# A change to a kernel

A Trainium2 kernel in raw Bass. Each change is traced through the code before it is run; then its result is given, and at the end why.

## The inputs

From the reference program:

~~~python
D_MODEL = 1024
BATCH = 1
SEQ = 1024
DEPTH = 2
GDN_HEADS = 4
GDN_HEAD_DIM = 128
GDN_WIDTH = GDN_HEADS * GDN_HEAD_DIM
GDN_CHUNK = 64
SHORT_CONV = 4
SSD_HEADS = 8
SSD_HEAD_DIM = 64
SSD_WIDTH = SSD_HEADS * SSD_HEAD_DIM
SSD_GROUPS = 2
SSD_STATE = 128
SSD_CHUNK = 64
SSD_XBC = SSD_WIDTH + 2 * SSD_GROUPS * SSD_STATE
HY_SPLITS = (GDN_WIDTH, GDN_WIDTH, GDN_WIDTH, GDN_WIDTH, GDN_HEADS, GDN_HEADS, SSD_WIDTH, SSD_XBC, SSD_HEADS)
HY_IN = sum(HY_SPLITS)
HY_OUT = GDN_WIDTH + SSD_WIDTH
NSA_HEADS = 16
NSA_KV_GROUPS = 2
NSA_HEAD_DIM = 64
NSA_KV = NSA_KV_GROUPS * NSA_HEAD_DIM
CMP_BLOCK = 32
CMP_STRIDE = 16
CMP_HIDDEN = 256
SEL_BLOCK = 64
SEL_TOPK = 6
WINDOW = 512
Q_BLOCK = 64
NSA_SPLITS = (NSA_HEADS * NSA_HEAD_DIM,) + (NSA_KV,) * 6 + (3 * NSA_HEADS,)
NSA_IN = sum(NSA_SPLITS)
NSA_OUT = NSA_HEADS * NSA_HEAD_DIM
D_FF = 256 * ((8 * D_MODEL // 3 + 255) // 256)
FFN_CONV = 3
EPS = 1e-6
SEL_FORCE = 1e9
kernel_name = 'hybrid_gdn_ssd_nsa_convffn'
~~~

The reference program's inputs, by name, type and shape:

~~~text
x: float32 [1, 1024, 1024]
norm_mix: float32 [2, 1024]
norm_ffn: float32 [2, 1024]
norm_final: float32 [1024]
hy_w_in: float32 [1, 1024, 3600]
gdn_conv: float32 [1, 4, 1536]
gdn_a_log: float32 [1, 4]
gdn_dt_bias: float32 [1, 4]
gdn_norm: float32 [1, 128]
ssd_conv: float32 [1, 4, 1024]
ssd_conv_bias: float32 [1, 1024]
ssd_a_log: float32 [1, 8]
ssd_dt_bias: float32 [1, 8]
ssd_d: float32 [1, 8]
ssd_norm: float32 [1, 512]
hy_w_out: float32 [1, 1024, 1024]
nsa_w_in: float32 [1, 1024, 1840]
cmp_pos_k: float32 [1, 32, 64]
cmp_w1_k: float32 [1, 2048, 256]
cmp_w2_k: float32 [1, 256, 64]
cmp_pos_v: float32 [1, 32, 64]
cmp_w1_v: float32 [1, 2048, 256]
cmp_w2_v: float32 [1, 256, 64]
nsa_w_out: float32 [1, 1024, 1024]
ffn_w_up: float32 [2, 1024, 5632]
ffn_conv: float32 [2, 3, 5632]
ffn_conv_bias: float32 [2, 5632]
ffn_w_down: float32 [2, 2816, 1024]
~~~

## The kernel

This version passes the check below. Parts that the changes do not touch are left out, as marked.

~~~python
import concourse.bass as bass
from concourse import mybir
from contextlib import ExitStack
UPTO = 99
def hybrid_nsa_program(nc, x, norm_mix, norm_ffn, norm_final, hy_w_in, gdn_conv, gdn_a_log, gdn_dt_bias,
                       gdn_norm, ssd_conv, ssd_conv_bias, ssd_a_log, ssd_dt_bias, ssd_d, ssd_norm, hy_w_out,
                       nsa_w_in, cmp_pos_k, cmp_w1_k, cmp_w2_k, cmp_pos_v, cmp_w1_v, cmp_w2_v, nsa_w_out,
                       ffn_w_up, ffn_conv, ffn_conv_bias, ffn_w_down, out):
    f32, f32r, i32 = mybir.dt.float32, mybir.dt.float32r, mybir.dt.int32
    ALU, ACT, AX = mybir.AluOpType, mybir.ActivationFunctionType, mybir.AxisListType
    P = 128
    SEQ, DM = x.shape[1], x.shape[2]
    MT = DM // P
    TT = SEQ // P
    HALF = 512
    EPS = 1e-6
    GH, SH = 4, 8
    NH = GH + SH
    DFF = ffn_w_down.shape[1]
    FT = DFF // P
    GROUPS = [(0, 8), (8, 7), (15, 7)]
    H16, DH, JH, NG = 16, 64, 8, 2
    NC = (SEQ - 32) // 16 + 1
    NB = SEQ // 64
    BIG = 1e30
    C_MIX, C_FFN, C_FIN, C_GCONV, C_SCONV, C_SBIAS = 0, 2 * MT, 4 * MT, 5 * MT, 5 * MT + 48, 5 * MT + 80
    C_FCONV = 128
    C_FBIAS = C_FCONV + 6 * 2 * FT
    C_SNORM = C_FBIAS + 4 * FT
    C_GNORM = C_SNORM + 4
    C_POS = 512
    U_QKV, U_ZA, U_XBC, U_ZB, U_HOUT = 0, 12, 16, 24, 28
    U_FFN = [36, 126]
    U_NSA, U_NOUT = 104, 118
    ctx = ExitStack()
    with ctx:
        def sb(name, shape, dt=f32):
            return ctx.enter_context(nc.sbuf_tensor(name, shape, dt))
        def sem(name):
            return ctx.enter_context(nc.semaphore(name))
        with nc.sbuf_tensor("YH", [P, MT, SEQ], f32r) as YH, nc.sbuf_tensor("YL", [P, MT, SEQ], f32r) as YL:
            pass
        Z = sb("Z", [P, 2 * MT, SEQ])
        H = sb("H", [P, MT, SEQ])
        HT = H[:, :, :].rearrange("p m (a n) -> p (m a) n", a=2)
        WR = sb("WR", [P, 2, MT, P])
        WH = sb("WH", [P, 2, MT, P], f32r)
        WL = sb("WL", [P, 2, MT, P], f32r)
        with nc.sbuf_tensor("MH", [P, 8, SEQ], f32r) as MH, nc.sbuf_tensor("ML", [P, 8, SEQ], f32r) as ML:
            pass
        X = sb("X", [P, 19, SEQ])
        XF = X[:, :, :].rearrange("p m n -> p (m n)")
        PTF = sb("PTF", [P, C_POS + 32])
        IDENT, ONES = sb("IDENT", [P, P]), sb("ONES", [P, P])
        UT = sb("UT", [P, P])
        GWH, GWL = sb("GWH", [P, MT, 48], f32r), sb("GWL", [P, MT, 48], f32r)
        ALOG, DTB, DSK = sb("ALOG", [P, NH]), sb("DTB", [P, NH]), sb("DSK", [P, 4])
        EPSC = sb("EPSC", [P, 2])
        SM = sb("SM", [P, 12, 96])
        SMF = SM[:, :, :].rearrange("p k n -> p (k n)")
        GATE = SMF[:, 384:768].rearrange("p (c n) -> p c n", c=TT)
        BB = SMF[:, 0:2 * TT * NB].rearrange("p (i b) -> p i b", b=NB)
        W2K = SMF[:, 768:1024].rearrange("p (f n) -> p f n", f=2)
        W2V = SMF[:, 1024:1152].rearrange("p (f n) -> p f n", f=2)
        SLOPE = sb("SLOPE", [P, H16])
        STAT = sb("STAT", [P, 3, 8])
        QSC = sb("QSC", [P, MT])
        CST = sb("CST", [P, 2, 3, JH])
        ZF = Z[:, :, :].rearrange("p m n -> p (m n)")
        KS2, KW2 = (14, 15), (16, 17)
        W1 = [ZF[:, i * 4096:(i + 1) * 4096].rearrange("p (l n) -> p l n", l=16) for i in range(2)]
        KV2 = [Z[:, 8 + 2 * i:10 + 2 * i, :] for i in range(2)]
        BLK = [ZF[:, (12 + 2 * i) * SEQ:(12 + 2 * i) * SEQ + 16 * NG * NC].rearrange("p (l g n) -> p l g n", l=16, g=NG)
               for i in range(2)]
        H1 = X[:, 9, 0:4 * NG * NC].rearrange("p (f n) -> p f n", f=4)
        KCM = X[:, 18, 0:NG * NC].rearrange("p (g n) -> p g n", g=NG)
        VCM = X[0:NC, 18, 128:256].rearrange("p (g n) -> p g n", g=NG)
        NDC = X[:, 18, 256:256 + TT * NC].rearrange("p (c n) -> p c n", c=TT)
        TRI = X[:, 18, 760:760 + NB * NB].rearrange("p (i j) -> p i j", i=NB)
        NDW, NDB = ZF[:, 0:640], ZF[:, 2944:2944 + SEQ]
        IMPP = ZF[:, 640:640 + 16 * 65].rearrange("p (i n) -> p i n", i=16)
        VI, MUL, ADD = [ZF[:, 1680 + i * 128:1808 + i * 128].rearrange("p (c b) -> p c b", c=TT) for i in range(3)]
        IMP = ZF[:, 2064:2320].rearrange("p (i b) -> p i b", b=NB)
        SELB = [ZF[:, 640 + i * 9 * P:640 + (i + 1) * 9 * P] for i in range(2)]
        PTR = [ZF[:, (4 + 2 * i) * SEQ:(6 + 2 * i) * SEQ] for i in range(2)]
        RGT, REQ = [PTR[i][:, 1280:1280 + 512].rearrange("p (c i j) -> p c i j", c=2, i=NB) for i in range(2)]
        CPN = PTR[0][:, 1280:1280 + JH * NC].rearrange("p (h n) -> p h n", h=JH)
        SR = [X[:, 8, :], X[:, 9, :], X[:, 10, :], X[:, 12, :]]
        OACC = Z[:, 8:16, :]
        VS, VW = 11, 13
        slopes = [2.0 ** (-8.0 * (h + 1) / H16) for h in range(H16)]
        OPENING = JH // 2
        cmp_order = [(2, g * JH, qt) for g in range(NG) for qt in reversed(range(TT))]
        long_windows = [(1, g * JH + 2 * m, qt) for g in range(NG) for qt in (7, 6, 5, 4) for m in range(4)]
        short_windows = [(1, g * JH + 2 * m, qt) for g in range(NG) for m in range(4) for qt in (3, 0, 2, 1)]
        steps = long_windows[:OPENING] + cmp_order[:1]
        at_ = OPENING
        for i in range(NG * TT):
            n_ = 1 if 2 <= i < 2 + OPENING else 2
            steps += cmp_order[i + 1:i + 2] + long_windows[at_:at_ + n_]
            at_ += n_
        first_select = [len(steps) // 2 + 4, len(steps) + 2]
        steps += short_windows
        SELECTED = len(steps)
        couples = [(g, c, TT - 1 - c) for g in range(NG) for c in range(TT // 2)]
        steps += [(0, g * JH + 2 * m, qt) for g, qa, qb in couples for m in range(JH // 2) for qt in (qb, qa)]
        PER_COUPLE = JH
        cmp_no = [sum(1 for st in steps[:p] if st[0] == 2) for p in range(len(steps) + 1)]
        def keys_of(qt, b):
            return (0, qt + 1) if b == 0 else (max(qt - 4, 0), min(qt, 4) + 1)
        pair_groups = [0]
        for b_, h_, qt_ in steps:
            pair_groups.append(pair_groups[-1] + (2 if b_ == 2 else (2 * keys_of(qt_, b_)[1] + 3) // 4))
        def selected_bias(p):
            b, h, qt = steps[p]
            at = 0 if qt < TT // 2 else TT - 1 - qt + 1
            return SELB[((p - SELECTED) // PER_COUPLE) % 2][:, at * P:(at + qt + 1) * P]
        def scores_of(p):
            return SR[(2 * p) % 4][:, 0:JH * NC].rearrange("p (h n) -> p h n", h=JH)
        MHF, MLF = [t[:, :, :].rearrange("p m n -> p (m n)") for t in (MH, ML)]
        LV = X[:, 18, 0:7 * P].rearrange("p (l n) -> p l n", l=7)
        LT = X[:, 18, 7 * P:8 * P]
        GWR = SMF[:, 0:MT * 48].rearrange("p (k n) -> p k n", k=MT)
        XI = SMF[:, 9 * 96:9 * 96 + 2 * P].rearrange("p (a n) -> p a n", a=2).bitcast(i32)
        PS = ctx.enter_context(nc.psum_tensor("PS", [P, 8, HALF], f32))
        PSF = PS[:, :, :].rearrange("p b n -> p (b n)")
        def ps_pair(a):
            return PSF[:, (4 + 2 * a) * HALF:(6 + 2 * a) * HALF]
        def X2(ap, k):
            return ap[:, k * SEQ:(k + 1) * SEQ]
        def out_tile(k):
            return 8 + k
        def gemm_ps(slot):
            return PSF[:, slot * 1024:slot * 1024 + 1024]
        xt_scratch = nc.dram_tensor("xt_scratch", [P, MT * SEQ], f32).ap()
# ... lines 136 to 157 left out
        (f_tap, f_tap2, f_silu, f_mid, f_hi, f_lo, h_chain) = [sem("ffn_" + n) for n in "tap tap2 silu mid hi lo h_chain".split()]
        (n_half, v_t, v_sb, k2_loaded, w1_loaded, w2_loaded, blk_ready, h1_ready, h1_sb, kv_ready, kv_sb, slopes_ready,
         ndc_ready, c_sub, c_mul, imp_c, gate_e, gate_ready,
         bb_ready) = [sem("nsa_" + n) for n in (
             "half v_t v_sb k2_loaded w1_loaded w2_loaded blk_ready h1_ready h1_sb kv_ready kv_sb slopes_ready "
             "ndc_ready c_sub c_mul imp_c gate_e gate_ready "
             "bb_ready").split()]
        (y_ready2, wb_ready, selb_ready, sc_ready, neg_ready, p_ready, tr_done, pt_sb, pv_done, o_used,
         ot_ready, ot_hi, fin_ready, ft_ready, fout_sb, out_stored) = [sem("att_" + n) for n in (
             "y_ready2 wb_ready selb_ready sc_ready neg_ready p_ready tr_done pt_sb pv_done o_used "
             "ot_ready ot_hi fin_ready ft_ready fout_sb out_stored").split()]
        def small(k, heads=NH):
            return SM[:, k, 0:TT * heads].rearrange("p (c h) -> p c h", c=TT)
        BETA, GAM, EGT, EL, EGL, DTT, GG = (small(k) for k in range(7))
        T0_, T1_, T2_, T3_ = (small(k) for k in range(7, 11))
        BEG = small(11, GH)
        GP = X[:, 17, 0:TT * 16].rearrange("p (c n) -> p c n", c=TT)
        def chunk(c):
            return slice(c * P, (c + 1) * P)
        def heads4(ap):
            return ap.rearrange("p (h n) -> p h n", h=4)
        def heads8(ap):
            return ap.rearrange("p (h n) -> p h n", h=8)
        def head(ap, h):
            return ap[:, h * P:(h + 1) * P]
        A_, DT_, EG_, BM_, M_, MT_, KBG_ = [], [], [], [], [], [], []
        QKT_, KD_, VB_, QD_ = [], [], [], []
# ... lines 185 to 196 left out
        U_, S_ = X[:, 16, 0:512], X[:, 16, 512:1024]
        def lv(pair, l, p):
            return 12 * pair + 2 * (l - 1) + p + 1
        def lm(pair, l, p):
            return 10 * pair + 2 * (l - 1) + p + 1
        def lb(pair, l, p):
            return 14 * pair + 2 * l + p + 1
        HF = H[:, :, :].rearrange("p m n -> p (m n)")
        W8_, EG8_ = [HF[:, 0:1024], HF[:, 1024:2048]], [HF[:, 2048:3072], HF[:, 3072:4096]]
        XD_ = [HT[:, 8], HT[:, 9]]
        XE_ = [HT[:, 10], HT[:, 11]]
        BT_ = [HT[:, 12], HT[:, 13]]
        HS_, HD_ = HT[:, 14], HT[:, 15]
# ... lines 210 to 234 left out
        def _(sp):
# ... lines 236 to 240 left out
            def load(n, slot, src):
                if not isinstance(n, int) or n >= 2:
                    sp.wait_ge(w_split, n - 1)
                sp.dma_start(WR[:, slot, 0:src.shape[1], :], src).then_inc(w_loaded[slot], 16)
            def columns(n0, w, col0, count):
                for u in range(count):
                    load(n0 + u, u % 2, w[:, :, col0 + u * P:col0 + (u + 1) * P])
# ... lines 248 to 278 left out
            if UPTO >= 4:
# ... lines 280 to 285 left out
                for dst, src in ((KS2, 10), (KW2, 12)):
                    for g, part in enumerate((lower, upper)):
                        for half in (lower, upper):
                            sp.dma_start(X[half, dst[g], :], X[part, src, :]).then_inc(k2_loaded, 16)
                sp.wait_ge(gp_ready, 2)
                for i in range(2):
                    for g, part in enumerate((lower, upper)):
                        sp.dma_start(KV2[i][lower, g, :], X[part, 8 + i, :]).then_inc(k2_loaded, 16)
                        sp.dma_start(KV2[i][upper, g, 0:SEQ - 1], X[part, 8 + i, 1:SEQ]).then_inc(k2_loaded, 16)
                for i, w1 in enumerate((cmp_w1_k, cmp_w1_v)):
                    sp.dma_start(W1[i], w1[0].rearrange("(l p) n -> p l n", p=P)).then_inc(w1_loaded, 16)
# ... lines 297 to 313 left out
        def _(pool):
            n_chain = [0]
            def link(ins):
                n_chain[0] += 1
                ins.then_inc(pool_chain, 1)
                pool.wait_ge(pool_chain, n_chain[0])
            link(pool.memset(IDENT[:, :], 0.0))
            pool.affine_select(out=IDENT[:, :], in_=IDENT[:, :], compare_op=ALU.not_equal, fill=1.0, base=0,
                               pattern=[[-1, P]], channel_multiplier=1).then_inc(consts, 1)
            link(pool.memset(ONES[:, :], 1.0))
            pool.affine_select(out=UT[:, :], in_=ONES[:, :], compare_op=ALU.is_ge, fill=0.0, base=0,
                               pattern=[[1, P]], channel_multiplier=-1).then_inc(consts, 1)
            pool.iota(XI[:, 0, :], pattern=[[1, P]], base=0, channel_multiplier=0).then_inc(ij_ready, 1)
            pool.iota(XI[:, 1, :], pattern=[[0, P]], base=0, channel_multiplier=1).then_inc(ij_ready, 1)
            def split(n, slot, k, loads):
                pool.wait_ge(w_loaded[slot], loads)
                if not isinstance(n, int) or n >= 2:
                    pool.wait_ge(gemm_done, n - 1)
                pool.tensor_tensor(WH[:, slot, 0:k, :], WR[:, slot, 0:k, :], ONES[:, :].unsqueeze(1).broadcast_to([P, k, P]),
                                   ALU.mult).then_inc(w_hi, 1)
                pool.wait_ge(w_hi, n + 1)
                pool.tensor_tensor(WL[:, slot, 0:k, :], WR[:, slot, 0:k, :], WH[:, slot, 0:k, :].bitcast(f32),
                                   ALU.subtract).then_inc(w_split, 1)
            def splits(n0, count, k=MT):
                for n in range(n0, n0 + count):
                    split(n, n % 2, k, 16 * (n // 2 + 1))
            def loop_splits(n0, pairs, k):
                with pool.Fori(0, pairs) as j:
                    for s in range(2):
                        split(j * 2 + (n0 + s), s, k, j * 16 + 16 * (n0 // 2 + 1))
            def gate_split(loads, count):
                pool.wait_ge(gw_loaded, loads)
                link(pool.tensor_copy(GWH[:, :, 0:count], GWR[:, :, 0:count]))
                pool.tensor_tensor(GWL[:, :, 0:count], GWR[:, :, 0:count], GWH[:, :, 0:count].bitcast(f32),
                                   ALU.subtract).then_inc(gw_split, 1)
            def y_lower(r, y0):
                for m in range(MT):
                    pool.wait_ge(yh_ready, r * MT + m + 1)
                    pool.tensor_tensor(YL[:, m, :], X[:, 17 + m % 2, :], YH[:, m, :].bitcast(f32),
                                       ALU.subtract).then_inc(y_ready, 1)
# ... lines 354 to 359 left out
            def prep(c):
                p = c % 2
                pool.wait_ge(dec_ready, 2 * c + 1)
                pool.tensor_tensor(heads4(A_[p]), heads4(A_[p]), LT.unsqueeze(1).broadcast_to([P, GH, P]),
                                   ALU.mult).then_inc(dmask, 1)
                pool.wait_ge(dec_ready, 2 * c + 2)
                pool.tensor_tensor(heads4(DT_[p]), heads4(DT_[p]), UT[:, :].unsqueeze(1).broadcast_to([P, GH, P]),
                                   ALU.mult).then_inc(tmask, 1)
                pool.wait_ge(eg_ready, c + 1)
                if c >= 2:
                    pool.wait_ge(o_ready, c - 1)
                pool.tensor_tensor(heads4(QD_[p]), qv[:, :, chunk(c)], heads4(EG_[p]), ALU.mult).then_inc(qd_ready, 1)
# ... lines 372 to 396 left out
                pool.tensor_tensor(heads8(W8), heads8(W8), UT[:, :].unsqueeze(1).broadcast_to([P, SH, P]),
                                   ALU.mult).then_inc(sdt_mask, 1)
                pool.wait_ge(seg_ready, c + 1)
                for g in range(2):
                    eg = heads4(EG8[:, g * 512:(g + 1) * 512])
                    pool.tensor_tensor(eg, eg, X[:, 6 + g, chunk(c)].unsqueeze(1).broadcast_to([P, 4, P]),
                                       ALU.mult).then_inc(ce_ready, 1)
                pool.wait_ge(xd_ready, c + 1)
                if c >= 2:
                    pool.wait_ge(st_ready, c - 1)
                pool.tensor_tensor(heads8(XE_[c % 2]), heads8(XD_[c % 2]),
                                   EL[:, c, GH:NH].unsqueeze(2).broadcast_to([P, SH, 64]), ALU.mult).then_inc(xe_ready, 1)
                pool.wait_ge(hs_ready, c + 1)
                pool.tensor_tensor(heads8(HD_), heads8(HS_), EGL[:, c, GH:NH].unsqueeze(2).broadcast_to([P, SH, 64]),
                                   ALU.mult).then_inc(hd_ready, 1)
            splits(U_ZB + 2, 2)
            splits(U_HOUT, 2)
            for k in range(MT):
                pool.wait_ge(os_hi, k + 1)
                pool.tensor_tensor(YL[:, k, :], X[:, out_tile(k), :], YH[:, k, :].bitcast(f32), ALU.subtract).then_inc(y_ready, 1)
            splits(U_HOUT + 2, MT - 2)
            def ffn_splits(l, norm_no, y0):
                n0 = U_FFN[l]
                splits(n0, 2)
                y_lower(norm_no, y0)
                for first, count in GROUPS:
                    skip = 1 if first == 0 else 0
                    loop_splits(n0 + 2 * skip, count - skip, MT)
                    loop_splits(n0 + 2 * count, MT // 2, count)
                    n0 += 2 * count + MT
            if UPTO < 3:
                return
            ffn_splits(0, 1, 2 * MT)
            if UPTO < 4:
                return
            for h in range(H16):
                g, j = divmod(h, JH)
                at = g * JH + (j % 2) * 4 + j // 2
                ins = pool.memset(SLOPE[:, at:at + 1], slopes[h])
            ins.then_inc(slopes_ready, 1)
            for m in range(MT):
                for part in range(2):
                    pool.wait_ge(slopes_ready, 2 * m + part + 1)
                    pool.memset(QSC[64 * part:64 * part + 64, m:m + 1], DH ** -0.5 / slopes[2 * m + part]).then_inc(slopes_ready, 1)
            pool.wait_ge(slopes_ready, 1 + H16)
            splits(U_NSA, 2)
            gate_split(48, 48)
            y_lower(2, 3 * MT)
            splits(U_NSA + 2, 12)
            splits(U_NOUT, 2)
            pool.wait_ge(h1_ready, 4)
            link(pool.iota(NDC, pattern=[[-P, TT], [16, NC]], base=31, channel_multiplier=-1,
                           allow_small_or_imprecise_dtypes=True))
            link(pool.affine_select(out=NDC, in_=NDC, compare_op=ALU.is_ge, fill=-BIG, base=-31,
                                    pattern=[[P, TT], [-16, NC]], channel_multiplier=1))
            pool.iota(VI[0:64], pattern=[[-2, TT], [1, NB]], base=0, channel_multiplier=0,
                      allow_small_or_imprecise_dtypes=True).then_inc(ndc_ready, 1)
            pool.wait_ge(ndc_ready, 1)
            pool.iota(VI[64:P], pattern=[[-2, TT], [1, NB]], base=-1, channel_multiplier=0,
                      allow_small_or_imprecise_dtypes=True).then_inc(ndc_ready, 1)
            pool.wait_ge(ndc_ready, 2)
            link(pool.memset(TRI, 1.0))
            pool.affine_select(out=TRI, in_=TRI, compare_op=ALU.is_gt, fill=0.0, base=0,
                               pattern=[[1, NB], [-1, NB]], channel_multiplier=0).then_inc(ndc_ready, 1)
            link(pool.memset(IMPP, 0.0))
            pool.wait_ge(k2_loaded, 16 * 16)
            link(pool.iota(NDW, pattern=[[1, 640]], base=-512, channel_multiplier=-1, allow_small_or_imprecise_dtypes=True))
            link(pool.affine_select(out=NDW, in_=NDW, compare_op=ALU.is_ge, fill=-BIG, base=512,
                                    pattern=[[-1, 640]], channel_multiplier=1))
            pool.affine_select(out=NDW, in_=NDW, compare_op=ALU.is_gt, fill=-BIG, base=0,
                               pattern=[[1, 640]], channel_multiplier=-1).then_inc(wb_ready, 1)
            link(pool.iota(NDB, pattern=[[1, SEQ]], base=-(SEQ - P), channel_multiplier=-1, allow_small_or_imprecise_dtypes=True))
            link(pool.affine_select(out=NDB, in_=NDB, compare_op=ALU.is_ge, fill=-BIG, base=SEQ - P,
                                    pattern=[[-1, SEQ]], channel_multiplier=1))
            for p, (b, h, qt) in enumerate(steps):
                if b == 2:
                    pool.wait_ge(c_sub, cmp_no[p] + 1)
                    pool.tensor_tensor(scores_of(p), scores_of(p), SLOPE[:, h:h + JH].unsqueeze(2).broadcast_to([P, JH, NC]),
                                       ALU.mult).then_inc(c_mul, 1)
            pool.wait_ge(bb_ready, NG * TT // 2)
            for c, (g, qa, qb) in enumerate(couples):
                if c >= 2:
                    pool.wait_ge(neg_ready, 2 * (SELECTED + PER_COUPLE * (c - 1)))
                at = 0
                for qt in (qa, qb):
                    w = (qt + 1) * P
                    pool.tensor_tensor(SELB[c % 2][:, at:at + w].rearrange("p (b k) -> p b k", k=64),
                                       NDB[:, SEQ - w:SEQ].rearrange("p (b k) -> p b k", k=64),
                                       BB[:, g * TT + qt, 0:w // 64].unsqueeze(2).broadcast_to([P, w // 64, 64]),
                                       ALU.add).then_inc(selb_ready, 1)
                    at += w
            splits(U_NOUT + 2, MT - 2)
            if UPTO < 5:
                return
            ffn_splits(1, 3, 4 * MT)
        @block.scalar
        def _(act):
            n_chain = [0]
            def link(ins):
                n_chain[0] += 1
                ins.then_inc(act_chain, 1)
                act.wait_ge(act_chain, n_chain[0])
            def norm(r, n0=None):
                for m in range(MT):
                    if n0 is None:
                        act.wait_ge(xt_used if m % 2 == 0 else xt_used_odd, m // 2 + 1)
                    else:
                        act.wait_ge(psum_free, n0 + m + 1)
                    if m >= 2:
                        act.wait_ge(sq_used, r * MT + m - 1)
                    act.activation(X[:, 16 + m % 2, :], H[:, m, :], ACT.Square).then_inc(sq_ready, 1)
                act.wait_ge(ss_ready, r + 1)
                act.activation(X[:, 16, :], PSF[:, 4 * HALF:6 * HALF], ACT.Sqrt, scale=1.0 / DM, bias=EPSC[:, 0:1]).then_inc(rt_ready, 1)
            def norm_upper(r):
                for m in range(MT):
                    act.wait_ge(yf_ready, r * MT + m + 1)
                    act.activation(YH[:, m, :], X[:, 17 + m % 2, :], ACT.Copy).then_inc(yh_ready, 1)
# ... lines 514 to 518 left out
            for half in range(2):
                act.dma_start(DSK[half * 64:half * 64 + 64, :], ssd_d[0, half::2].partition_broadcast(64), allow_slow_non_contiguous=True).then_inc(vec_loaded, 16)
            for m in range(0, MT, 2):
                act.wait_ge(xt_ready, m + 1)
# ... lines 523 to 525 left out
            def conv_tap(n, tile, wcol, bcol):
                act.wait_ge(gemm_done, n + 1)
                bias = 0.0 if bcol is None else PTF[:, bcol:bcol + 1]
                act.activation(X[:, tile, :], gemm_ps(n % 2), ACT.Identity, scale=PTF[:, wcol:wcol + 1], bias=bias).then_inc(tap_ready, 1)
                act.wait_ge(psum_free, n + 1)
                act.activation(X[:, tile, :], X[:, tile, :], ACT.Silu).then_inc(conv_act, 1)
# ... lines 532 to 559 left out
            def prep(c):
                p = c % 2
                act.wait_ge(dif_ready, 2 * c + 1)
                act.activation(A_[p], A_[p], ACT.Exp, scale=-1.0).then_inc(dec_ready, 1)
                act.wait_ge(dif_ready, 2 * c + 2)
                act.activation(DT_[p], DT_[p], ACT.Exp).then_inc(dec_ready, 1)
                if c >= 2:
                    act.wait_ge(u_ready, c - 1)
                act.activation(EG_[p], PS[:, 4 + 3 * p, :], ACT.Exp).then_inc(eg_ready, 1)
# ... lines 569 to 637 left out
            def ffn(l, norm_no):
# ... lines 639 to 641 left out
                for first, count in GROUPS:
                    with act.Fori(0, count) as j:
# ... lines 644 to 651 left out
                        act.wait_ge(f_mid, j + (pairs + 1))
                        act.activation(MHF[:, bass.ds(j * SEQ, SEQ)], X[:, 16, :], ACT.Copy).then_inc(f_hi, 1)
                    n0 += 2 * count + MT
                    pairs += count
# ... lines 656 to 661 left out
            norm_upper(2)
            act.wait_ge(slopes_ready, 1 + H16)
            for u in range(14):
                n = U_NSA + u
# ... lines 666 to 672 left out
            for i in range(4):
                act.wait_ge(h1_ready, i + 1)
                act.wait_ge(k2_loaded, 16 * 16)
                act.activation(H1[:, i, :], PS[:, i, 0:NG * NC], ACT.Silu).then_inc(h1_sb, 1)
            def exp_step(p):
                b, h, qt = steps[p]
                if b == 2:
                    act.wait_ge(c_mul, cmp_no[p] + 1)
                    act.activation(scores_of(p), scores_of(p), ACT.Exp).then_inc(p_ready, 2)
                    return
                w = keys_of(qt, b)[1] * P
                for n in (2 * p, 2 * p + 1):
                    act.wait_ge(neg_ready, n + 1)
                    act.activation(SR[n % 4][:, 0:w], SR[n % 4][:, 0:w], ACT.Exp, scale=-1.0, bias=STAT[:, 0, n % 8:n % 8 + 1],
                                   accum_out=STAT[:, 1, n % 8:n % 8 + 1]).then_inc(p_ready, 1)
            def evacuate(p):
                b, h, qt = steps[p]
                tiles, rows = (JH, NC) if b == 2 else (2 * keys_of(qt, b)[1], P)
                if p >= 2:
                    act.wait_ge(pv_done, p - 1)
                for i, g in enumerate(range(pair_groups[p], pair_groups[p + 1])):
                    w = min(4, tiles - 4 * i) * P
                    act.wait_ge(tr_done, g + 1)
                    act.activation(PTR[p % 2][0:rows, i * 512:i * 512 + w], PS[0:rows, 4 + g % 2, 0:w], ACT.Copy).then_inc(pt_sb, 1)
# ... lines 697 to 714 left out
        def _(dve):
            n_chain = [0]
            def link(ins):
                n_chain[0] += 1
                ins.then_inc(dve_chain, 1)
                dve.wait_ge(dve_chain, n_chain[0])
            def norm_sums(r, m):
                if m == 0:
                    return
                dve.wait_ge(sq_ready, r * MT + m + 1)
                if m == 1:
                    dve.tensor_tensor(X[:, 18, :], X[:, 16, :], X[:, 17, :], ALU.add).then_inc(sq_used, 2)
                else:
                    ins = dve.tensor_tensor(X[:, 18, :], X[:, 18, :], X[:, 16 + m % 2, :], ALU.add)
                    ins.then_inc(sq_used, 1)
                dve.wait_ge(sq_used, r * MT + m + 1)
            def norm_apply(r, wcol, y0):
                dve.wait_ge(rt_ready, r + 1)
                link(dve.reciprocal(X[:, 16, :], X[:, 16, :]))
                for m in range(MT):
                    if m >= 2:
                        dve.wait_ge(y_ready, y0 + m - 1)
                    dve.scalar_tensor_tensor(out=X[:, 17 + m % 2, :], in0=H[:, m, :], scalar=PTF[:, wcol + m:wcol + m + 1],
                                             in1=X[:, 16, :], op0=ALU.mult, op1=ALU.mult).then_inc(yf_ready, 1)
# ... lines 739 to 751 left out
            def conv_taps(n, tile, wcol, stride):
                for d in range(1, 4):
                    if d == 1:
                        dve.wait_ge(tap_ready, conv_no[0] + 1)
                        conv_no[0] += 1
                    ins = dve.scalar_tensor_tensor(out=X[:, tile, d:], in0=gemm_ps(n % 2)[:, 0:SEQ - d],
                                                   scalar=PTF[:, wcol + (3 - d) * stride:wcol + (3 - d) * stride + 1],
                                                   in1=X[:, tile, d:], op0=ALU.mult, op1=ALU.add)
                    if d < 3:
                        link(ins)
                    else:
                        ins.then_inc(psum_free, 1)
# ... lines 764 to 895 left out
            def weights_state(c):
                dve.wait_ge(cb_ready, c + 1)
                dve.wait_ge(sdt_mask, c + 1)
                for g in range(2):
                    w = heads4(W8_[c % 2][:, g * 512:(g + 1) * 512])
                    dve.tensor_tensor(w, w, PS[:, 2, g * P:(g + 1) * P].unsqueeze(1).broadcast_to([P, 4, P]),
                                      ALU.mult).then_inc(w_ready, 1)
# ... lines 903 to 929 left out
            def residual(n0, r, last):
                for m in range(MT):
                    n = n0 + m
                    dve.wait_ge(gemm_done, n + 1)
                    dve.tensor_tensor(H[:, m, :], H[:, m, :], gemm_ps(n % 2), ALU.add).then_inc(psum_free, 1)
                    if last and m >= 1:
                        norm_sums(r, m - 1)
                if last:
                    norm_sums(r, MT - 1)
            dve.wait_ge(restored, 16)
            residual(U_HOUT, 1, UPTO > 2)
            def ffn(l, norm_no, y0, last):
# ... lines 942 to 945 left out
                for first, count in GROUPS:
                    with dve.Fori(0, count) as j:
                        for s in range(2):
                            dve.wait_ge(f_tap, j * 2 + (2 * pairs + s + 1))
                            for d in (1, 2):
                                tap = C_FCONV + l * 6 * FT + (2 - d) * 2 * FT + s * FT + first
                                dve.scalar_tensor_tensor(out=X[:, 16 + s, d:], in0=gemm_ps(s)[:, 0:SEQ - d],
                                                         scalar=PTF[:, bass.ds(j + tap, 1)], in1=X[:, 16 + s, d:],
                                                         op0=ALU.mult, op1=ALU.add).then_inc(f_tap2 if d == 1 else psum_free, 1)
# ... lines 955 to 959 left out
                        dve.wait_ge(f_hi, j + (pairs + 1))
                        dve.tensor_tensor(MLF[:, bass.ds(j * SEQ, SEQ)], X[:, 16, :], MHF[:, bass.ds(j * SEQ, SEQ)].bitcast(f32),
                                          ALU.subtract).then_inc(f_lo, 1)
                    n0 += 2 * count
                    pairs += count
                    if first + count < FT:
                        with dve.Fori(0, MT // 2) as m:
                            for s in range(2):
                                dve.wait_ge(gemm_done, m * 2 + (n0 + s + 1))
                                part = HF[:, bass.ds(m * 2 * SEQ + s * SEQ, SEQ)]
                                dve.tensor_tensor(part, part, gemm_ps(s), ALU.add).then_inc(psum_free, 1)
                        n0 += MT
# ... lines 972 to 987 left out
            dve.reciprocal(GATE, GATE).then_inc(gate_ready, 1)
            dve.wait_ge(k2_loaded, 16 * 16)
            for i in range(2):
                for g in range(NG):
                    src = bass.AP(KV2[i].tensor, KV2[i].offset + g * SEQ, [list(KV2[i].ap[0]), [2, 16], [16, NC]])
                    dve.tensor_tensor(BLK[i][:, :, g, :], src, PTF[:, C_POS + 16 * i:C_POS + 16 * i + 16].unsqueeze(2).broadcast_to([P, 16, NC]),
                                      ALU.add).then_inc(blk_ready, 1)
            dve.wait_ge(kv_ready, 1)
            dve.tensor_copy(KCM, PS[:, 4, 0:NG * NC].rearrange("p (g n) -> p g n", g=NG)).then_inc(kv_sb, 1)
            dve.tensor_copy(VCM, PS[0:NC, 5, 0:P].rearrange("p (g n) -> p g n", g=NG)).then_inc(kv_sb, 1)
            dve.wait_ge(ndc_ready, 3)
            link(dve.tensor_scalar(MUL, VI, -1.0, None, ALU.is_lt))
            link(dve.tensor_scalar(ADD, VI, -1.0, 1e9, ALU.is_ge, ALU.mult))
            link(dve.tensor_scalar(VI, VI, 0.0, -2e9, ALU.is_gt, ALU.mult))
            link(dve.tensor_tensor(ADD, ADD, VI, ALU.add))
            link(dve.memset(MUL[:, :, 0:1], 0.0))
            link(dve.memset(ADD[:, :, 0:1], 1e9))
            def cmp_front(p):
# ... lines 1006 to 1008 left out
                if p >= 2:
                    dve.wait_ge(tr_done, pair_groups[p - 1])
                    dve.wait_ge(imp_c, cmp_no[p - 1])
                dve.tensor_tensor(cs.rearrange("p (e h) n -> p e h n", e=2), PS[:, 0:4:2, 0:4 * NC].rearrange("p e (h n) -> p e h n", h=4),
                                  NDC[:, qt, :].unsqueeze(1).unsqueeze(1).broadcast_to([P, 2, 4, NC]), ALU.add).then_inc(neg_ready, 2)
                dve.wait_ge(neg_ready, 2 * p + 2)
                link(dve.tensor_reduce(out=top, in_=cs, op=ALU.max, axis=AX.X))
                link(dve.tensor_scalar(top, top, -1e20, None, ALU.max))
                dve.tensor_tensor(cs, cs, top.unsqueeze(2).broadcast_to([P, JH, NC]), ALU.subtract).then_inc(c_sub, 1)
            def cmp_back(p):
                b, h, qt = steps[p]
                cs, rs, scale = scores_of(p), CST[:, cmp_no[p] % 2, 1, :], CST[:, cmp_no[p] % 2, 2, :]
                dve.wait_ge(p_ready, 2 * p + 2)
                link(dve.tensor_reduce(out=rs, in_=cs, op=ALU.add, axis=AX.X))
                link(dve.tensor_scalar(rs, rs, 1e-30, None, ALU.max))
                link(dve.reciprocal(rs, rs))
                link(dve.tensor_tensor(scale.rearrange("p (m e) -> p e m", e=2), rs.rearrange("p (e m) -> p e m", e=2),
                                       GATE[:, qt, h:h + JH].rearrange("p (m e) -> p e m", e=2), ALU.mult))
                link(dve.tensor_tensor(CPN, cs, rs.unsqueeze(2).broadcast_to([P, JH, NC]), ALU.mult))
                dve.tensor_reduce(out=IMPP[:, (h // JH) * TT + qt, 1:1 + NC], in_=CPN.rearrange("p h n -> p n h"), op=ALU.add,
                                  axis=AX.X).then_inc(imp_c, 1)
            def cmp_out(p):
# ... lines 1031 to 1043 left out
            def cols(g, t):
                return IMPP[:, g * TT:(g + 1) * TT, t:t + 4 * NB - 3:4]
            def importance(g):
                v = IMP[:, g * TT:(g + 1) * TT, :]
                dve.wait_ge(imp_c, (g + 1) * TT)
                link(dve.tensor_tensor(v, cols(g, 1), cols(g, 2), ALU.add))
                link(dve.tensor_tensor(v, v, cols(g, 3), ALU.add))
                link(dve.scalar_tensor_tensor(out=v, in0=v, scalar=2.0, in1=cols(g, 0), op0=ALU.mult, op1=ALU.add))
                link(dve.tensor_tensor(v, v, cols(g, 4), ALU.add))
                link(dve.tensor_tensor(v, v, MUL, ALU.mult))
                link(dve.tensor_tensor(v, v, ADD, ALU.add))
            def select(k, done):
                dve.wait_ge(imp_c, done)
                v = IMP[:, 2 * k:2 * k + 2, :]
                vi, vj = v.unsqueeze(3).broadcast_to([P, 2, NB, NB]), v.unsqueeze(2).broadcast_to([P, 2, NB, NB])
                link(dve.tensor_tensor(RGT, vj, vi, ALU.is_gt))
                link(dve.tensor_tensor(REQ, vj, vi, ALU.is_equal))
                link(dve.tensor_tensor(REQ, REQ, TRI.unsqueeze(1).broadcast_to([P, 2, NB, NB]), ALU.mult))
                link(dve.tensor_tensor(RGT, RGT, REQ, ALU.add))
                link(dve.tensor_reduce(out=v, in_=RGT, op=ALU.add, axis=AX.X))
                dve.tensor_scalar(BB[:, 2 * k:2 * k + 2, :], v, 5.5, -BIG, ALU.is_ge, ALU.mult).then_inc(bb_ready, 1)
            def bias_step(p):
                b, h, qt = steps[p]
# ... lines 1067 to 1073 left out
                else:
                    dve.wait_ge(wb_ready, 1)
                    bias = NDW[:, 640 - w:640]
                for n in (2 * p, 2 * p + 1):
                    dve.wait_ge(sc_ready, n + 1)
# ... lines 1079 to 1084 left out
            def out_step(p):
# ... lines 1086 to 1092 left out
                link(dve.reciprocal(scale, STAT[:, 1, at:at + 2]))
                link(dve.tensor_tensor(scale, scale, GATE[:, qt, (1 + b) * H16 + h:(1 + b) * H16 + h + 2], ALU.mult))
                dve.wait_ge(pv_done, p + 1)
                if p >= 1:
# ... lines 1097 to 1135 left out
        def _(pe):
            def unit(n, slot, k, hi, lo, first_of=None):
                pe.wait_ge(w_split, n + 1)
                if not isinstance(n, int) or n >= 2:
                    pe.wait_ge(psum_free, n - 1)
                for i in range(k):
                    if first_of is not None:
                        pe.wait_ge(y_ready, first_of + i + 1)
                    for w, y in ((WH, hi), (WH, lo), (WL, hi)):
                        for a in range(2):
                            ins = pe.matmul(PS[:, 2 * slot + a, :], w[:, slot, i, :], y[:, i, a * HALF:(a + 1) * HALF],
                                            start=(i == 0 and w is WH and y is hi), stop=(i == k - 1 and w is WL))
                ins.then_inc(gemm_done, 1)
            def units(n0, count, first_of=None):
                for u in range(count):
                    unit(n0 + u, u % 2, MT, YH, YL, first_of if u == 0 else None)
            def norm_sum(r):
                pe.wait_ge(sq_used, (r + 1) * MT)
                for a in range(2):
                    ins = pe.matmul(PS[:, 4 + a, :], ONES[:, :], X[:, 18, a * HALF:(a + 1) * HALF], start=True, stop=True)
                ins.then_inc(ss_ready, 1)
            pe.wait_ge(consts, 3)
# ... lines 1158 to 1173 left out
            for n in range(12):
                unit(n, n % 2, MT, YH, YL, 0 if n == 0 else None)
                if 3 <= n <= 10:
# ... lines 1177 to 1180 left out
                    for a in range(2):
                        ins = pe.matmul(ps_pair(t % 2)[:, a * HALF:(a + 1) * HALF], ONES[:, :],
                                        X2(HF, t % 4)[:, a * HALF:(a + 1) * HALF], start=True, stop=True)
                    ins.then_inc(cn_ss, 1)
            def gate_columns(count, done):
                for tt in range(TT):
                    for i in range(MT):
                        for w, y in ((GWH, YH), (GWH, YL), (GWL, YH)):
                            ins = pe.matmul(PS[:, 4, tt * count:(tt + 1) * count], y[:, i, chunk(tt)], w[:, i, 0:count],
                                            start=(i == 0 and w is GWH and y is YH), stop=(i == MT - 1 and w is GWL))
                ins.then_inc(done, 1)
# ... lines 1192 to 1195 left out
            gg = GG.rearrange("p c h -> p (c h)")
            pe.matmul(PS[:, 5, 0:96], UT[:, :], gg, start=True, stop=True)
            pe.matmul(PS[:, 5, 96:192], ONES[:, :], gg, start=True, stop=True).then_inc(gam_ready, 1)
            def each(out, lhs, rhs, done):
                for h in range(GH):
                    ins = pe.matmul(head(out, h), head(lhs, h), head(rhs, h), start=True, stop=True)
                ins.then_inc(done, 1)
            def prep(c):
# ... lines 1204 to 1207 left out
                for h in range(GH):
                    ins = pe.matmul(head(PS[:, 4 + 3 * p, :], h), GG[:, c, h:h + 1].broadcast_to([P, P]), UT[:, :], start=True, stop=True)
                ins.then_inc(bc_ready, 1)
                if c >= 1:
# ... lines 1212 to 1222 left out
                for h in range(GH):
                    ins = pe.matmul(head(PS[:, 2 * p, :], h), X[:, 4 + h, cs], X[:, 4 + h, cs], start=True, stop=True)
                ins.then_inc(kk_ready, 1)
                if c >= 2:
                    pe.wait_ge(o_sb, c - 1)
                for h in range(GH):
                    ins = pe.matmul(head(PS[:, 1 + 2 * p, :], h), X[:, 4 + h, cs], X[:, h, cs], start=True, stop=True)
                ins.then_inc(qk_ready, 1)
            pe.wait_ge(psum_free, 12)
# ... lines 1232 to 1405 left out
            def head_part(h):
                return slice(64 * (h % 2), 64 * (h % 2) + 64)
# ... lines 1408 to 1496 left out
_INS = ["x", "norm_mix", "norm_ffn", "norm_final", "hy_w_in", "gdn_conv", "gdn_a_log", "gdn_dt_bias", "gdn_norm",
# ... lines 1498 to 1500 left out
_OUTS = [((1, 1024, 1024), "float32")]
def kernel(**inputs):
# ... lines 1503 to 1508 left out
    for name in _INS:
        a = _np.ascontiguousarray(inputs[name])
        arrays[f"in_{name}_dram"] = a
        args.append(nc.dram_tensor(f"in_{name}_dram", a.shape, _mybir.dt.from_np(a.dtype), kind="ExternalInput").ap())
    for i, (shape, dtype) in enumerate(_OUTS):
        dt = _mybir.dt.from_np(_np.dtype(dtype))
        args.append(nc.dram_tensor(f"out_{i}_dram", shape, dt, kind="ExternalOutput").ap())
# ... lines 1516 to 1519 left out
~~~

## The check

Each version is built for the chip and then run in the instruction-level simulator with its race detector on. The run must end, and the outputs must be finite and agree with the reference within bounds. A version can fail by a data race, a semaphore race, a deadlock, NaN or inf, wrong values, a read of memory that it has not written, or a refusal by the build. The simulator fills memory that was never written with NaN and refuses most reads of bytes that still belong to an earlier tile.

## Change 1, to the kernel above

~~~diff
--- before.py
+++ after.py
@@ -75,9 +75,9 @@
         H1 = X[:, 9, 0:4 * NG * NC].rearrange("p (f n) -> p f n", f=4)
         KCM = X[:, 18, 0:NG * NC].rearrange("p (g n) -> p g n", g=NG)
         VCM = X[0:NC, 18, 128:256].rearrange("p (g n) -> p g n", g=NG)
-        NDC = X[:, 18, 256:256 + TT * NC].rearrange("p (c n) -> p c n", c=TT)
-        TRI = X[:, 18, 760:760 + NB * NB].rearrange("p (i j) -> p i j", i=NB)
-        NDW, NDB = ZF[:, 0:640], ZF[:, 2944:2944 + SEQ]
+        NDC = ZF[:, 0:TT * NC].rearrange("p (c n) -> p c n", c=TT)
+        TRI = ZF[:, 2320:2320 + NB * NB].rearrange("p (i j) -> p i j", i=NB)
+        NDW, NDB = X[:, 18, 256:896], ZF[:, 2944:2944 + SEQ]
         IMPP = ZF[:, 640:640 + 16 * 65].rearrange("p (i n) -> p i n", i=16)
         VI, MUL, ADD = [ZF[:, 1680 + i * 128:1808 + i * 128].rearrange("p (c b) -> p c b", c=TT) for i in range(3)]
         IMP = ZF[:, 2064:2320].rearrange("p (i b) -> p i b", b=NB)
@@ -439,6 +439,12 @@
                     pool.wait_ge(slopes_ready, 2 * m + part + 1)
                     pool.memset(QSC[64 * part:64 * part + 64, m:m + 1], DH ** -0.5 / slopes[2 * m + part]).then_inc(slopes_ready, 1)
             pool.wait_ge(slopes_ready, 1 + H16)
+            pool.wait_ge(slopes_ready, 1 + H16)
+            link(pool.iota(NDW, pattern=[[1, 640]], base=-512, channel_multiplier=-1, allow_small_or_imprecise_dtypes=True))
+            link(pool.affine_select(out=NDW, in_=NDW, compare_op=ALU.is_ge, fill=-BIG, base=512,
+                                    pattern=[[-1, 640]], channel_multiplier=1))
+            pool.affine_select(out=NDW, in_=NDW, compare_op=ALU.is_gt, fill=-BIG, base=0,
+                               pattern=[[1, 640]], channel_multiplier=-1).then_inc(wb_ready, 1)
             splits(U_NSA, 2)
             gate_split(48, 48)
             y_lower(2, 3 * MT)
@@ -459,12 +465,6 @@
             pool.affine_select(out=TRI, in_=TRI, compare_op=ALU.is_gt, fill=0.0, base=0,
                                pattern=[[1, NB], [-1, NB]], channel_multiplier=0).then_inc(ndc_ready, 1)
             link(pool.memset(IMPP, 0.0))
-            pool.wait_ge(k2_loaded, 16 * 16)
-            link(pool.iota(NDW, pattern=[[1, 640]], base=-512, channel_multiplier=-1, allow_small_or_imprecise_dtypes=True))
-            link(pool.affine_select(out=NDW, in_=NDW, compare_op=ALU.is_ge, fill=-BIG, base=512,
-                                    pattern=[[-1, 640]], channel_multiplier=1))
-            pool.affine_select(out=NDW, in_=NDW, compare_op=ALU.is_gt, fill=-BIG, base=0,
-                               pattern=[[1, 640]], channel_multiplier=-1).then_inc(wb_ready, 1)
             link(pool.iota(NDB, pattern=[[1, SEQ]], base=-(SEQ - P), channel_multiplier=-1, allow_small_or_imprecise_dtypes=True))
             link(pool.affine_select(out=NDB, in_=NDB, compare_op=ALU.is_ge, fill=-BIG, base=SEQ - P,
                                     pattern=[[-1, SEQ]], channel_multiplier=1))
~~~

### Trace

1. The diff, hunk by hunk.
   - Hunk 1: NDC moves from X tile 18, columns 256:760, to ZF 0:504. TRI moves from X tile 18, columns 760:1016, to ZF 2320:2576. NDW moves from ZF 0:640 to X tile 18, columns 256:896.
   - Hunk 2: Pool gains a repeated `slopes_ready` wait, then an iota and two selects on NDW ending in `wb_ready`, before `splits(U_NSA, 2)`.
   - Hunk 3: the later NDW block leaves, and with it `pool.wait_ge(k2_loaded, 16 * 16)`.

2. Operands. NDW keeps its f32 dtype, 128 partitions and 640 contiguous columns, so iota and affine_select on SBUF stay legal. NC is 63, so TT * NC = 504 and NB * NB = 256. No allocation is added. `wb_ready` still rises once, and DVE still waits for 1. The two `link` calls shift position, but Pool numbers them in program order, so `pool_chain` still matches. The doubled wait asks 17 of a count that is already 17.

3. Does moved NDC or TRI collide inside ZF? VI, MUL and ADD fill 1680:2064, IMP 2064:2320, TRI 2320:2576, NDB 2944:3968, IMPP 640:1680. NDC ends at 504. These are disjoint. W1[0] covers 0:4096 and is read by the hidden-layer matmuls; both NDC and TRI are still written after `pool.wait_ge(h1_ready, 4)`, the guard VI in the same region also sits behind.

4. SELB[1] is ZF 1792:2944 and overwrites TRI. Is TRI still read then? `pool.wait_ge(bb_ready, NG * TT // 2)` asks 8, and each `select` increments `bb_ready` after its TRI multiply, chained by `link`. All eight selects are past TRI before SELB is written. SELB[0] starts at 640, above NDC.

5. The removed `k2_loaded` wait. Its DMAs write X tiles 14 to 17 and KV2 in Z tiles 8 to 11. The next Pool writes go to NDB, Z tiles 2 and 3, inside W1[0], already released by `h1_ready`. DVE has its own `dve.wait_ge(k2_loaded, 16 * 16)`. Nothing printed needs the removed wait for NDB.

6. NDW now shares X tile 18. KCM takes 0:126 and VCM 128:256, both below 256. Who else uses the tile? `norm_sums` writes `X[:, 18, :]` whole, for m = 1 to 7, and PE's `norm_sum` reads both halves of it. So where does the new NDW write fall relative to norm 2?

7. Pool's order: `ffn_splits(0, 1, 2 * MT)`, SLOPE and QSC memsets, NDW, `splits(U_NSA, 2)`, `gate_split`, `y_lower(2, 3 * MT)`. FFN 0 has units 36 to 36 + 2*22 + 3*8 - 1 = 103, which agrees with U_NSA = 104. Pool's last split, n = 103, waits `gemm_done` at 102, which covers units 0 to 101. Units 102 and 103 may still be unissued: PE needs `w_split` of 104 for unit 103, which this very split supplies.

8. Norm 2 needs the final H. Its last tile comes from unit 103, whose residual add follows `gemm_done` 104. The ffn and late lines that call `norm_sums(2, m)` are partly left out, but `norm_upper(2)` and `y_lower(2, ...)` show that norm 2 precedes the NSA units, and its H tile 7 cannot be squared before unit 103 completes. Thus the sum for m = 7 lands on X tile 18 after Pool's last FFN split, and PE reads it later.

9. Does any wait put NDW behind that sum? Between the split and NDW, Pool waits only on `w_hi`, `slopes_ready` and its own `pool_chain`. All the `slopes_ready` increments are Pool's memsets. None names `sq_used` or `ss_ready`. The first wait that follows norm 2 is `yh_ready` in `y_lower(2, ...)`, which stands after NDW.

10. The reverse direction: does DVE's sum or PE's read wait for NDW? `norm_sums` waits `sq_ready` and `sq_used`; PE waits `sq_used`; `wb_ready` is awaited only in `bias_step`. Columns 256:896 therefore have Pool writes and DVE read-modify-writes unordered. The engines run independently, as the Trainium skill's overview states, with only semaphores between them.

11. Consequences beyond the race: the norm 2 sum could take in NDW values, or the DVE writes could destroy NDW, which is no longer rebuilt later. Either would damage values, but the unordered pair is met earlier.

12. The ZF moves and the dropped wait close. The NDW write against the norm 2 accumulation in X tile 18 is unordered on every schedule, since no semaphore path joins the two. The forecast is a data race reported there.

Verdict before the run: it fails with a data race (chance of passing: 3 in 100).

### Result

The version failed with a data race.

~~~text
RaceCondition: Single-core race (core 0)
WRITE(X) without proper synchronization with prior op WRITE(X) which is DVE instruction #651, but this WRITE is only synchronized with DVE instructions through #646.
Prior Instruction I-5382 : DVE TensorTensor wait:S[sq_ready]>=21 out=[dt.float32@X_set+18432:[[19456, 128], [1, 1024]]] in=[dt.float32@X_set+18432:[[19456, 128], [1, 1024]], dt.float32@X_set+16384:[[19456, 128], [1, 1024]]] op=AluOpType.add  update:S[sq_used]++1
Current Instruction I-1284 :  PL Iota wait:S[nsa_slopes_ready]>=17 out=[dt.float32@X_set+18688:[[19456, 128], [1, 640]]] pattern=[[1, 640]] base=-512 channel_multiplier=-1  update:S[pool_chain]++1
~~~

## Trying a fix

Step 9 found it: Pool's Iota I-1284 on NDW waits only slopes_ready>=17, while DVE's add I-5382, instruction #651, writes X tile 18; Pool is synchronized through #646. `norm_apply` also uses tile 18 for odd m, so NDW must follow `h1_ready` 4, the old guard there.

~~~diff
--- before.py
+++ after.py
@@ -440,10 +440,4 @@
                     pool.memset(QSC[64 * part:64 * part + 64, m:m + 1], DH ** -0.5 / slopes[2 * m + part]).then_inc(slopes_ready, 1)
             pool.wait_ge(slopes_ready, 1 + H16)
-            pool.wait_ge(slopes_ready, 1 + H16)
-            link(pool.iota(NDW, pattern=[[1, 640]], base=-512, channel_multiplier=-1, allow_small_or_imprecise_dtypes=True))
-            link(pool.affine_select(out=NDW, in_=NDW, compare_op=ALU.is_ge, fill=-BIG, base=512,
-                                    pattern=[[-1, 640]], channel_multiplier=1))
-            pool.affine_select(out=NDW, in_=NDW, compare_op=ALU.is_gt, fill=-BIG, base=0,
-                               pattern=[[1, 640]], channel_multiplier=-1).then_inc(wb_ready, 1)
             splits(U_NSA, 2)
             gate_split(48, 48)
@@ -452,4 +446,9 @@
             splits(U_NOUT, 2)
             pool.wait_ge(h1_ready, 4)
+            link(pool.iota(NDW, pattern=[[1, 640]], base=-512, channel_multiplier=-1, allow_small_or_imprecise_dtypes=True))
+            link(pool.affine_select(out=NDW, in_=NDW, compare_op=ALU.is_ge, fill=-BIG, base=512,
+                                    pattern=[[-1, 640]], channel_multiplier=1))
+            pool.affine_select(out=NDW, in_=NDW, compare_op=ALU.is_gt, fill=-BIG, base=0,
+                               pattern=[[1, 640]], channel_multiplier=-1).then_inc(wb_ready, 1)
             link(pool.iota(NDC, pattern=[[-P, TT], [16, NC]], base=31, channel_multiplier=-1,
                            allow_small_or_imprecise_dtypes=True))
~~~

`h1_ready` 4 follows the NSA projections, which need norm 2's finished YH and YL, so every norm use of tile 18 precedes NDW. The columns lie inside the span NDC and TRI held from the same point. `wb_ready` no longer follows the IMPP memset, but `c_mul` and `p_ready` still order IMPP before `cmp_back`. The remaining risk is a left-out line that uses tile 18 or ZF while the moved tables live. Chance of passing: 86 in 100.

The patched version passed the check.

The run confirms that NDW built behind `pool.wait_ge(h1_ready, 4)` ends the race; the patched version was not run on a chip. The patch cures the fault and keeps the moves, but gives up the early build. "NDW must follow `h1_ready` 4" is too strong: a place right after `splits(U_NSA + 2, 12)` is ordered behind norm 2 too. "Every norm use" means norm 2's and earlier: later norms reuse tile 18. What `h1_ready` follows rests on left-out lines.

## Why change 1 failed

The deciding rule, from the code and the message: program order on Pool does not order DVE. Before the change NDW lay in ZF, and what Pool wrote to tile 18's upper columns, NDC and TRI, came after `y_lower(2, 3 * MT)` and the `h1_ready` wait.

A chip would be harmed: the iota can corrupt the running sum, and `norm_apply` at m = 3, 5, 7 waits on `y_ready` that Pool raises after issuing NDW, then overwrites the whole tile.

The trace in hindsight. The forecast before the first run was right. Steps 6 to 10 decided it.

Step 6 left a use out: `norm_apply` rewrites tile 18 for m = 1, 3, 5, 7, and `norm_upper` and `y_lower` read it. Step 11's "could destroy NDW" is therefore weaker than the code allows. Step 8 used the m = 7 sum; the message's add is the one for m = 4, also unordered.

Step 3's release of W1[0] rested on left-out PE lines, step 8 on left-out FFN lines, and step 10's "awaited only in" on partly printed code. The ZF moves and the dropped `k2_loaded` wait remain in the patched version, whose run shows no fault there in the simulator; no run tested either alone.

To carry over. When a constant moves into a scratch tile and its build moves earlier in an engine's stream, list every read and write of the bytes it takes there, alternating indices such as `17 + m % 2` included. For each one that belongs before the constant's life, find the wait, or the chain of waits, that puts the new write after it.
